# A change to a kernel

A Trainium2 kernel in raw Bass. Each change is traced through the code before it is run; then its result is given, and at the end why.

## The inputs

From the reference program:

~~~python
D_MODEL = 1024
BATCH = 1
SEQ = 256
DEPTH = 1
CHUNK = 64
Q_BLOCK = 128
A_HEADS = 8
A_HEAD_DIM = D_MODEL // 16
A_WIDTH = A_HEADS * A_HEAD_DIM
POOL_WINDOWS = (2, 4, 8, 16)
POOL_GROUPS = len(POOL_WINDOWS)
POOL_WIDTH = D_MODEL // 4
POOL_GROUP_DIM = POOL_WIDTH // POOL_GROUPS
CONV_WIDTH = D_MODEL // 4
CONV_K = 3
N_BRANCH = 3
MIX_WIDTH = A_WIDTH + POOL_WIDTH + CONV_WIDTH
D_FF = 4 * D_MODEL
RMS_EPS = 1e-6
NEG_INF = -1e30
IN_COLS = 3 * A_WIDTH + A_HEADS + POOL_WIDTH + 3 * CONV_WIDTH + N_BRANCH * D_MODEL
MIX_WIDTH_2 = D_MODEL
HEAD_DIM = 64
A_WIDTH_2 = D_MODEL // 4
B_WIDTH = D_MODEL // 2
C_WIDTH = D_MODEL // 4
A_HEADS_2 = A_WIDTH_2 // HEAD_DIM
B_HEADS = B_WIDTH // HEAD_DIM
C_GROUPS = C_WIDTH // HEAD_DIM
IN_COLS_2 = 2 * A_WIDTH_2 + 3 * B_WIDTH + 2 * C_WIDTH
CHUNK_2 = 128
MOBA_BLOCK = 256
MOBA_TOPK = 3
Q_BLK = 64
CONV_WIDTH_2 = 31
MEM_LEN = 256
X_HEADS = 4
X_HEAD_DIM = D_MODEL // X_HEADS
D_FF_2 = 4 * D_MODEL
EPS = 1e-6
def setup_inputs(seed=0):
    out = dict(first_inputs(seed))
    for name, value in second_inputs(seed + 1).items():
        if name != "x":
            out[name + "_2"] = value
    return out
def setup_inputs(seed=0):
    import zlib
    import numpy as np
    out = dict(_drawn_inputs(seed))
    spreads = {}
    factors = {'g_mix_post': 2.904,
     'g_ff_pre': 2.889,
     'g_ff_post': 3.222,
     'b_f': 64.0,
     'pool_scale': 2.904,
     'gate_ln_g_2': 14.076,
     'gate_ln_b_2': 35.165,
     'b_s_2': 25.903,
     'b_dw_2': 3.026,
     'conv_gn_b_2': 20.365,
     'conv_gn_g_2': 4.137,
     'post_ffn_g_2': 2.732}
    for name, (base, spread) in spreads.items():
        noise = np.random.default_rng([zlib.crc32(name.encode()), seed]).standard_normal(out[name].shape)
        drawn = base * np.exp(spread * noise) if base else spread * noise
        out[name] = __import__('jax').numpy.asarray(drawn.astype(out[name].dtype))
    for name, factor in factors.items():
        out[name] = (out[name] * factor).astype(out[name].dtype)
    return out
~~~

## The kernel

This version passes the check below. Parts that the changes do not touch are left out, as marked.

~~~python
from contextlib import ExitStack
import numpy as np
import concourse.bass as bass
import concourse.mybir as mybir
from concourse.alu_op_type import AluOpType as ALU
F32 = mybir.dt.float32
F32R = mybir.dt.float32r
ACT = mybir.ActivationFunctionType
AX = mybir.AxisListType
P = 128
D = 1024
S = 256
NT = S // P
KD = D // P
UK = 2
# ... lines 16 to 35 left out
W_DW, W_CONV, C_POOL, C_BDW, C_GNG, C_GNB, C_LNG, C_LNB = (COL_AT[n] for n in (
# ... lines 37 to 104 left out
def as_f32(ap):
    return ap.bitcast(F32)
# ... lines 107 to 112 left out
        self.sem, self.base = sem, base
    def at(self, n):
        return self.sem, self.base + n
# ... lines 116 to 122 left out
class Turn:
    NAMES = ("norm_squares", "norm_rstd", "normed", "turned", "turned_hi", "turned_lo", "norm_made")
    def __init__(self, shared, scaled_first, halves=(1, 1), made=0):
# ... lines 126 to 129 left out
        self.turned = shared.stage("turned", KD // 2)
        self.hi = shared.stage("turned_hi", KD)
        self.lo = shared.stage("turned_lo", KD)
        self.made = shared.stage("norm_made", made)
# ... lines 134 to 148 left out
class FeedForward:
    NAMES = ("hidden_out", "hidden_taken", "hidden_squared", "hidden_hi", "hidden_made")
    def __init__(self, shared, u0):
# ... lines 152 to 155 left out
        self.hi = shared.stage("hidden_hi", 2 * FF_STEPS)
        self.made = shared.stage("hidden_made", FF_STEPS)
class Attention:
    NAMES = ("scores", "logits_read", "logit_max", "exp", "exp_recip", "prob", "prob_turned", "probT",
             "attended", "attended_hi", "attended_br")
    def __init__(self, shared):
        (self.scores, self.logits, self.max, self.exp, self.recip, self.prob, self.turned, self.probT, self.out,
         self.br_hi, self.br) = (shared.stage(name, 4) for name in self.NAMES)
class Signals:
    def __init__(self, new):
# ... lines 166 to 178 left out
        self.ident_ok, self.upper_ok, self.mask_ok, self.dist_ok, self.consts_ok, self.wsT_ok, self.pad_zero = (
            new("ident_ok"), new("upper_f32_ok"), new("mask_ok"), new("dist_ok"), new("consts_ok"), new("wsT_ok"),
# ... lines 181 to 186 left out
        self.ff1t, self.in2t = Turn(turns, True, halves=(1, 2), made=KD), Turn(turns, True)
# ... lines 188 to 219 left out
        self.gate_shift, self.ws_sums, self.gate_rows = new("gate_shift"), new("w_s_row_sums"), new("gate_rows")
# ... lines 221 to 229 left out
class Memory:
    def __init__(self, nc, ctx):
# ... lines 232 to 234 left out
        self.hi = sb("hi_ring", [RING, UK, UN], F32R)
        self.lo = sb("lo_ring", [RING, UK, UN], F32R)
        with nc.sbuf_tensor("ada_ring", [P, 2, UK, UN], F32) as ada_raw, nc.sbuf_tensor("ada_acc", [P, 4, UN], F32) as acc:
# ... lines 238 to 241 left out
        with nc.sbuf_tensor("h_f32", [P, KD, S], F32) as h_f32:
            self.h_f32 = h_f32[:, :, :]
        self.mem_k_lo = sb("mem_k_lo", [KD, S], F32R)
        self.h_both = sb("h_hi_lo", [KD, 2, S], F32R)
        self.h_hi, self.h_lo = self.h_both[:, :, 0, :], self.h_both[:, :, 1, :]
        self.br_hi = sb("branch_hi", [KD, S], F32R)
        self.br_lo = sb("branch_lo", [KD, S], F32R)
        with nc.sbuf_tensor("mem_k", [P, KD, S], F32) as mem_k:
# ... lines 250 to 264 left out
        self.ones = sb("ones", [P])
# ... lines 266 to 270 left out
        self.adacol = sb("ada_cols", [32])
# ... lines 272 to 286 left out
        self.ws_T = sb("w_s_T", [4, P])
        self.bs_row = sb("b_s_rows", [2, P])
        self.banks = ctx.enter_context(nc.psum_tensor("bank", [P, 8, UN], F32))
        self.bank = [self.banks[:, b, :] for b in range(8)]
# ... lines 291 to 309 left out
        self.hid = self.h_f32[:, 0:4]
# ... lines 311 to 325 left out
    def chunk_ps(self, k):
        return self.bank[4 + k // 2][:, (k % 2) * S:(k % 2) * S + S]
# ... lines 328 to 337 left out
        self.engine, self.sem, self.n = engine, sem, 0
# ... lines 339 to 382 left out
        load(u)
        for a in range(ADA_FIRST, ADA_UNITS):
            if ada_at(a) == u + 1:
                load_ada(a)
    for tt in range(NT):
        for n in range(2):
            cs = slice(n * UN, n * UN + UN)
            sp.wait_ge(*s.post_ff2.x.at(2 * tt + n + 1))
            sp.dma_start(out[0][tt * P:tt * P + P, cs], m.x[:, tt, cs]).then_inc(s.out_done, DMA)
    sp.wait_ge(s.out_done, 2 * NT * DMA)
def act_program(nc, t, m, s):
    act = nc.scalar
    own = Own(act, s.act_own)
    bank, cols, stat, mix, gates = m.bank, m.cols, m.stat, m.mix, m.gates
    def hi(u):
        if u >= UNITS:
            return
        act.wait_ge(s.raw_in[m.slot(u)], (u // RING + 1) * DMA)
        if u >= RING:
            act.wait_ge(s.used, u - (RING - 1))
        act.copy(m.hi[:, m.slot(u)], m.raw[:, m.slot(u)]).then_inc(s.hi_done, 1)
    def after(u):
        hi(u + RING)
    def square_sum(turn, tt, src, junk=m.junk):
        act.activation(junk, src[:, tt, :], ACT.Square, accum_out=stat[:, tt:tt + 1]).then_inc(turn.squares.sem, 1)
        act.wait_ge(*turn.squares.at(tt + 1))
    def scale_rows(turn, tt, src, dst):
        act.wait_ge(*turn.rstd.at(tt + 1))
        act.activation(dst[:, tt, :], src[:, tt, :], ACT.Copy,
                       scale=stat[:, 4 + tt:5 + tt]).then_inc(turn.normed.sem, 1)
    def gain_hi(turn, gain, dst, pairs=range(KD // 2), ps=m.chunk_ps, single=None):
        for b in pairs:
            act.wait_ge(*turn.turned.at(b + 1))
            for k in (2 * b, 2 * b + 1):
# ... lines 417 to 426 stand in the diff
            for k in (2 * b, 2 * b + 1):
                own.then(act.activation(m.h_f32[:, k, :], src(k), ACT.Identity, bias=shift[:, k:k + 1],
                                        scale=gain[:, k:k + 1]))
                act.copy(m.h_hi[:, k, :], m.h_f32[:, k, :]).then_inc(turn.hi.sem, 1)
    def take_half(u_end, b, dst, sem):
        act.wait_ge(s.used, u_end)
        act.copy(dst, bank[b][:, :]).then_inc(sem, 1)
    def take_hi(u_end, b0, dst, sem):
        act.wait_ge(s.used, u_end)
        for i in range(2):
            act.copy(pair(dst, 2 * i), bank[b0 + i][:, :]).then_inc(sem, 1)
    def take_values(u_end, b0, n):
        act.wait_ge(s.used, u_end)
        for i in range(2):
            act.copy(m.mem_v[:, i, n * UN:n * UN + UN], bank[b0 + i][:, :]).then_inc(s.mem_values, 1)
    def load_row(dst, name, sem, c0=0):
        act.dma_start(dst, t[name][0:1, c0:c0 + D].broadcast_to([P, D])).then_inc(sem, DMA)
    def post_square(post, n, tt, b):
        i = 20 + 2 * tt + n
        act.activation(m.junk[:, tt * UN:tt * UN + UN], bank[b][:, :], ACT.Square,
                       accum_out=stat[:, i:i + 1]).then_inc(post.squares.sem, 1)
        act.wait_ge(*post.squares.at(post.nth(n, tt)))
    def post_squares(post, n, banks, u_end):
        act.wait_ge(s.used, u_end)
        for tt in range(NT):
            post_square(post, n, tt, banks[tt])
    def exponentials(a, g, soft):
        act.wait_ge(*a.max.at(g + 1))
        _, negmx, rsum = m.pair_stats(g)
        for e, tt, c0, c1 in parts():
            i = 2 * e + tt
            ins = act.activation(soft[:, e, c0:c1], soft[:, e, c0:c1], ACT.Exp, bias=negmx[:, i:i + 1], scale=0.125,
                                 accum_out=rsum[:, i:i + 1])
        ins.then_inc(a.exp.sem, 1)
    def normalize(a, g, soft):
        act.wait_ge(*a.recip.at(g + 1))
        _, _, rsum = m.pair_stats(g)
        for e, tt, c0, c1 in parts():
            i = 2 * e + tt
            ins = act.activation(soft[:, e, c0:c1], soft[:, e, c0:c1], ACT.Copy, scale=rsum[:, i:i + 1])
        ins.then_inc(a.prob.sem, 1)
    def take_both(a, g, b, turned):
        act.wait_ge(*a.turned.at(g + 1))
        act.copy(turned, m.banks[:, b:b + 2, 0:384]).then_inc(a.probT.sem, 1)
    def attended_hi(a, g, b, tile, n=1):
        act.wait_ge(*a.out.at(g + 1))
        act.copy(m.br_hi[:, tile:tile + n].rearrange("p a s -> p (a s)"), bank[b][:, 0:n * S]).then_inc(a.br_hi.sem, 1)
# ... lines 474 to 479 left out
    for tt in range(NT):
        scale_rows(s.xm, tt, m.x, m.norm)
    for b in (1, 2, 3):
        act.wait_ge(*s.xm.turned.at(b + 1))
        act.copy(pair(m.h_f32, 2 * b), bank[4 + b][:, :]).then_inc(s.x_turned, 1)
    hi(0)
    def affine_quarter(q):
# ... lines 487 to 489 left out
        affine_hi(s.xm, m.adacol[:, 8:16], m.adacol[:, 0:8], (q,), (lambda k: m.h_f32[:, k, :]) if q else m.chunk_ps)
    affine_quarter(0)
    for q in range(RING - 1):
        u = RING * q
        if q == 0:
            hi(u + 1)
        hi(u + 2)
        act.wait_ge(s.used, u + 1)
        act.copy(m.v_more[q - 1] if q else m.v_tok[:, 0, :], bank[4][:, :]).then_inc(s.v_part, 1)
        hi(u + 3)
        hi(u + 4)
        hi(u + 5)
# ... lines 502 to 510 left out
    act.activation(m.tmp16[:, 0, :], m.tmp16[:, 1, :], ACT.Ln, bias=1.0).then_inc(s.fl_ln, 1)
# ... lines 512 to 516 left out
        for g, at in enumerate(ATT1_AT):
# ... lines 518 to 530 left out
    for c in range(6):
        for j in range(RING):
# ... lines 533 to 542 left out
            if 4 <= i < 4 + TAPS3:
                k = i - 4
                act.wait_ge(s.conv_in, 1)
                for tile in range(2):
                    at = W_CONV + 2 * k + tile
                    ins = act.activation(m.conv_taps[k][:, tile, :], m.pad_u[:, tile, k:k + S], ACT.Copy,
                                         scale=cols[:, at:at + 1])
                ins.then_inc(s.conv_tap, 1)
            if i == 13:
                act.wait_ge(s.mixers_ps, 1)
                act.wait_ge(s.conv_ok, 1)
                act.activation(m.br_hi[:, 4, :], bank[7][:, 0:S], ACT.Copy, scale=cols[:, C_POOL:C_POOL + 1])
                act.activation(m.br_hi[:, 5, :], bank[7][:, S:2 * S], ACT.Copy,
                               scale=cols[:, C_POOL + 1:C_POOL + 2]).then_inc(s.mixers_hi, 1)
                act.copy(m.br_hi[:, 6:8, :], m.conv_y1).then_inc(s.mixers_hi, 1)
# ... lines 558 to 562 left out
    def merged_hi(n):
        for i in range(2):
            act.wait_ge(s.merged_turned, 2 * n + i + 1)
            act.copy(two(m.h_hi, 4 * n + 2 * i), m.merged_ps(n, i)).then_inc(s.merged_hi, 1)
    for j in range(2 * RING):
        after(BRANCH + j)
        if j < NT:
            if j == 0:
                act.wait_ge(s.mem_in, DMA)
                act.wait_ge(*s.att1.scores.at(4))
            square_sum(s.mem, j, m.mem, m.kT[:, :, :].rearrange("p a s -> p (a s)"))
        elif j < 2 * NT:
            scale_rows(s.mem, j - NT, m.mem, m.mem)
        if j == RING + 1:
            merged_hi(0)
    for j in range(RING):
        if j == 1:
            merged_hi(1)
        if j == RING - 1:
            post_squares(s.post1, 0, OUT_BANKS[0], OUT + RING)
        after(OUT + j)
        if j in (1, 2):
            gain_hi(s.mem, cols[:, G_MEM:G_MEM + KD], m.memT_hi, range(2 * j - 2, 2 * j))
    act.wait_ge(*s.post1.ahead.at(1))
    post_square(s.post1, 1, 0, OUT_BANKS[1][0])
    after(OUT + RING)
    after(OUT + RING + 1)
    act.wait_ge(s.ff_cols, 2)
    act.wait_ge(*s.post1.x.at(1))
    square_sum(s.ff1t, 0, m.x)
    act.wait_ge(s.used, OUT + 2 * RING)
    post_square(s.post1, 1, 1, OUT_BANKS[1][1])
    after(OUT + RING + 2)
    after(OUT + RING + 3)
# ... lines 597 to 603 stand in the diff
    def feed_forward(f, post, beside=None):
        def hidden_hi(j, w2_end, tile0):
            if w2_end is not None:
                act.wait_ge(s.used, w2_end)
            for i in range(2):
                act.wait_ge(*f.squared.at(2 * j + i + 1))
                act.copy(pair(m.br_hi, tile0 + 2 * i), pair(m.hid, 2 * i)).then_inc(f.hi.sem, 1)
        def hidden_out(j, u_end, banks):
            act.wait_ge(s.used, u_end)
            if j:
                act.wait_ge(*f.made.at(j))
            for i in range(2):
                if j:
                    ins = act.copy(m.hid[:, 2 * i:2 * i + 2, :], m.banks[:, banks[i]:banks[i] + 2, S:2 * S])
                else:
                    ins = act.copy(pair(m.hid, 2 * i), bank[banks[0] + i][:, :])
                ins.then_inc(f.out.sem, 1)
        u = f.u0
        for q in range(RING):
            after(u + q)
        hidden_out(0, u + RING, FF_LEAD)
        hidden_hi(0, None, 0)
        u += RING
        for i in range(FF_STEPS - 1):
            last = i == FF_STEPS - 2
            for q in range(RING):
                after(u + q)
            hidden_out(i + 1, u + RING, FF_BANKS if i else FF_NEXT)
            if last:
                hidden_hi(i + 1, None, 4)
            for q in range(RING):
                after(u + RING + q)
                if beside:
                    beside(i, q)
# ... lines 638 to 660 left out
    gain_hi(s.in2t, cols[:, G_MIX2:G_MIX2 + KD], m.h_hi)
# ... lines 662 to 670 left out
    for u0, dst, sem, b0 in ((Q2, m.qT, s.q2_out, 2), (K2, m.kT, s.k2_out, 0)):
# ... lines 672 to 678 left out
    def follow(step):
# ... lines 680 to 690 left out
        if step == 10:
            act.wait_ge(s.gate_shift, 1)
            for tt in range(NT):
                v = m.vg[:, tt, :]
                act.activation(v, v, ACT.Identity, bias=m.gate_stat[:, 4 + tt:5 + tt],
                               scale=m.gate_stat[:, 6 + tt:7 + tt]).then_inc(s.v_normed, 1)
# ... lines 697 to 705 left out
        if step == 17:
            act.wait_ge(s.conv_scaled, 1)
            for tile in range(2):
                ins = act.activation(m.conv_y2[:, tile, :], m.conv_y2[:, tile, :], ACT.Silu,
                                     bias=cols[:, C_GNB + tile:C_GNB + tile + 1],
                                     scale=cols[:, C_GNG + tile:C_GNG + tile + 1])
# ... lines 712 to 715 left out
    for j in range(RING):
        if j == 0:
            act.wait_ge(s.used, MEM_K1 + 2)
            act.copy(pair(m.mem_k_hi, 6), bank[2][:, :]).then_inc(s.mem_keys_hi, 1)
# ... lines 720 to 750 left out
    gain_hi(s.xqt, cols[:, G_X2:G_X2 + KD], m.h_hi)
# ... lines 752 to 756 left out
    def cross_exponentials(h):
        act.wait_ge(*s.cross.max.at(h + 1))
        _, negmx, rsum = m.head_stats(h)
        for tt in range(NT):
            ins = act.activation(m.cross_prob[h][:, tt, :], bank[4 + h % 2][:, tt * S:tt * S + S], ACT.Exp,
                                 bias=negmx[:, tt:tt + 1], scale=m.r_logit[:, tt:tt + 1], accum_out=rsum[:, tt:tt + 1])
        ins.then_inc(s.cross.exp.sem, 1)
    def cross_turned(h):
        act.wait_ge(*s.cross.turned.at(h + 1))
        act.copy(m.probT[:, h % 2, :], bank[6][:, :]).then_inc(s.cross.probT.sem, 1)
# ... lines 767 to 806 left out
    gain_hi(s.ff2t, cols[:, G_FF2:G_FF2 + KD], m.h_hi, single=0)
# ... lines 808 to 810 left out
def dve_program(nc, m, s):
    dve = nc.vector
    own = Own(dve, s.dve_own)
    bank, cols, stat, mix, gates = m.bank, m.cols, m.stat, m.mix, m.gates
    ada_ops = [0]
    def lo(u):
# ... lines 817 to 819 left out
        dve.tensor_tensor(m.lo[:, m.slot(u)], m.raw[:, m.slot(u)], as_f32(m.hi[:, m.slot(u)]),
                          ALU.subtract).then_inc(s.lo_done, 1)
# ... lines 822 to 835 left out
            if a in (ADA_FIRST, ADA_FIRST + KD):
                dve.wait_ge(s.mix_cols_ps, RING)
            if a == ADA_FIRST + 2 * KD:
                dve.wait_ge(s.gate_row_ps, 1)
            ins = dve.tensor_scalar(acc, w, m.silu_c[:, 0:1], None, ALU.mult)
        else:
            if k == 0:
                dve.wait_ge(s.ada_used, a)
            else:
                own.wait()
            ins = dve.scalar_tensor_tensor(out=acc, in0=w, scalar=m.silu_c[:, kc:kc + 1], in1=acc, op0=ALU.mult,
                                           op1=ALU.add)
        if k == 0 and n == 1:
            own.mark(ins)
        else:
            ins.then_inc(s.ada_used, 1)
    def ada_beside(u):
        if any(ada_at(a) == u for a in range(ADA_FIRST, ADA_UNITS)):
            ada()
    def after(u):
        lo(u + RING)
        ada_beside(u + RING)
    def scale_rows(turn, tt, src):
        dve.wait_ge(*turn.rstd.at(tt + 1))
        w = D // turn.halves[tt]
        for c in range(0, D, w):
            dve.tensor_scalar(m.norm[:, tt, c:c + w], src[:, tt, c:c + w], stat[:, 4 + tt:5 + tt], None,
                              ALU.mult).then_inc(turn.normed.sem, 1)
    def gain_lo(turn, gain, dst_hi, dst_lo, pairs=range(KD // 2), ps=m.chunk_ps, single=None):
        for b in pairs:
            for k in (2 * b, 2 * b + 1):
                dve.wait_ge(*turn.hi.at(k + 1 if b == single else 2 * b + 2))
                dve.scalar_tensor_tensor(out=dst_lo[:, k, :], in0=ps(k), scalar=gain[:, k:k + 1],
                                         in1=as_f32(dst_hi[:, k, :]), op0=ALU.mult,
# ... lines 870 to 880 stand in the diff
        for b in pairs:
            for k in (2 * b, 2 * b + 1):
                shifted_lo(turn, k)
    def take_half(u_end, b, dst, sem):
        dve.wait_ge(s.used, u_end)
        dve.tensor_copy(dst, bank[b][:, :]).then_inc(sem, 1)
    def take_lo(hi_done, b0, hi, dst, sem, n=0):
        for i in range(2):
            dve.wait_ge(hi_done, n + i + 1)
            dve.tensor_tensor(pair(dst, 2 * i), bank[b0 + i][:, :], as_f32(pair(hi, 2 * i)), ALU.subtract).then_inc(sem, 1)
    def keys_lo(n, k):
        dve.wait_ge(s.mem_keys_hi, n + 1)
        dve.tensor_tensor(pair(m.mem_k_lo, k), bank[2][:, :], as_f32(pair(m.mem_k_hi, k)), ALU.subtract).then_inc(s.mem_keys, 1)
    def ada_columns(ps_ok, done, b, n, at, b_at, gain=None):
        dve.wait_ge(ps_ok, 8)
        dve.tensor_tensor(m.adacol[:, at:at + n], bank[b][:, 0:n], cols[:, B_ADA + b_at:B_ADA + b_at + n],
                          ALU.add).then_inc(done, 1)
        if gain is not None:
            dve.wait_ge(done, 1)
            last = m.adacol[:, at + n - KD:at + n]
            dve.scalar_tensor_tensor(out=last, in0=last, scalar=1.0, in1=cols[:, gain:gain + KD], op0=ALU.add,
                                     op1=ALU.mult).then_inc(done, 1)
    def ada_row(ps_ok, rows_in, done, dst, b0):
        dve.wait_ge(ps_ok, 1)
        dve.wait_ge(rows_in, 2 * DMA)
        for i in range(2):
            cs = slice(i * UN, i * UN + UN)
            dve.tensor_tensor(dst[:, cs], dst[:, cs], bank[b0 + i][:, :], ALU.add).then_inc(done, 1)
            dve.wait_ge(done, 2 * i + 1)
            dve.tensor_tensor(dst[:, cs], dst[:, cs], m.rowtmp[:, cs], ALU.mult).then_inc(done, 1)
    def post_scale(post, n, tt, b, row, factor=None):
        dve.wait_ge(*post.squares.at(post.nth(n, tt)))
        cs = slice(n * UN, n * UN + UN)
        if factor is None:
# ... lines 915 to 951 left out
    def attended_lo(a, g, b, tile, n=1):
        dve.wait_ge(*a.br_hi.at(g + 1))
        flat = slice(tile, tile + n)
        dve.tensor_tensor(m.br_lo[:, flat].rearrange("p a s -> p (a s)"), bank[b][:, 0:n * S],
                          as_f32(m.br_hi[:, flat].rearrange("p a s -> p (a s)")), ALU.subtract).then_inc(a.br.sem, 1)
    def split_to_branch(src, tile, n, done):
        ks = slice(tile, tile + n)
        own.then(dve.tensor_copy(m.br_hi[:, ks, :], src))
        dve.tensor_tensor(m.br_lo[:, ks, :], src, as_f32(m.br_hi[:, ks, :]), ALU.subtract).then_inc(done, 1)
    dve.wait_ge(s.cols_in, DMA)
    dve.wait_ge(s.silu_ok, 1)
    def norm_columns(q, b):
# ... lines 964 to 966 left out
        dve.tensor_tensor(quarter(m.adacol, 0), bank[b][:, 0:4].rearrange("p (a b) -> p a b", b=2),
                          quarter(cols, B_ADA), ALU.add).then_inc(s.mix_cols, 1)
        dve.wait_ge(s.mix_cols, 2 * q + 1)
        scale = m.adacol[:, 8 + 2 * q:10 + 2 * q]
        dve.scalar_tensor_tensor(out=scale, in0=scale, scalar=1.0, in1=cols[:, G_MIX + 2 * q:G_MIX + 2 * q + 2],
# ... lines 972 to 983 left out
    dve.tensor_tensor(m.lo[:, 0, 0, :], m.raw[:, 0, 0, :], as_f32(m.hi[:, 0, 0, :]), ALU.subtract).then_inc(s.lo_first, 1)
    norm_columns(0, 0)
    dve.tensor_tensor(m.lo[:, 0, 1, :], m.raw[:, 0, 1, :], as_f32(m.hi[:, 0, 1, :]), ALU.subtract).then_inc(s.lo_done, 1)
    ada()
    shifted_lo(s.xm, 0)
    ada()
    shifted_lo(s.xm, 1)
    for q in range(RING - 1):
        u = RING * q
        if q == 0:
            lo(u + 1)
        for _ in range(2 * UK if q else UK):
            ada()
        lo(u + 2)
        for _ in range(UK):
            ada()
        lo(u + 3)
        for _ in range(UK):
            ada()
        lo(u + 4)
        norm_columns(q + 1, 4)
        lo(u + 5)
# ... lines 1006 to 1034 left out
    own.then(dve.tensor_tensor(lf, m.tmp16[:, 2, :], m.tmp16[:, 0, :], ALU.subtract))
# ... lines 1036 to 1038 left out
    def attention1(step):
        if step == 1:
# ... lines 1041 to 1046 left out
            dve.scalar_tensor_tensor(out=m.key_sums[rows, :], in0=as_f32(m.key_round[rows, :]),
# ... lines 1048 to 1051 left out
        for g, at in enumerate(ATT1_AT):
# ... lines 1053 to 1057 left out
        for g, at in enumerate(ATT1_AT):
# ... lines 1059 to 1065 left out
    for c in range(6):
        for j in range(RING):
# ... lines 1068 to 1075 left out
            if i == 13:
                dve.wait_ge(s.mixers_hi, 1)
                for tile in range(2):
                    ins = dve.scalar_tensor_tensor(out=m.br_lo[:, 4 + tile, :], in0=bank[7][:, tile * S:tile * S + S],
                                                   scalar=cols[:, C_POOL + tile:C_POOL + tile + 1],
                                                   in1=as_f32(m.br_hi[:, 4 + tile, :]), op0=ALU.mult, op1=ALU.subtract)
                ins.then_inc(s.mixers_br, 1)
                dve.wait_ge(s.mixers_hi, 2)
                dve.tensor_tensor(m.br_lo[:, 6:8, :], m.conv_y1, as_f32(m.br_hi[:, 6:8, :]),
                                  ALU.subtract).then_inc(s.mixers_br, 1)
    def merged_lo(n):
        for i in range(2):
            k = 4 * n + 2 * i
            dve.wait_ge(s.merged_hi, 2 * n + i + 1)
            dve.tensor_tensor(two(m.h_lo, k), m.merged_ps(n, i), as_f32(two(m.h_hi, k)),
                              ALU.subtract).then_inc(s.merged_lo, 1)
    for n in range(2):
        for br, (units, banks) in enumerate(zip(((0, 1), (2,), (3,)), BRANCH_BANKS[n])):
            for j in units:
                u = BRANCH + RING * n + j
                if j == units[-1]:
                    dve.wait_ge(s.used, u + 1)
                    dve.wait_ge(s.gates_out, 12)
                    for i, b in enumerate(banks):
                        g = pair(gates, KD * br + 4 * n + 2 * i)
                        dve.tensor_tensor(g if br else pair(m.h_f32, 4 * n + 2 * i), g, bank[b][:, :],
                                          ALU.mult).then_inc(s.gated, 1)
                    for i in range(2 if br else 0):
                        dve.wait_ge(s.gated, 6 * n + 2 * br + i + 1)
                        if br == 2:
                            dve.wait_ge(s.merged_two, 2 * n + i + 1)
                        acc = pair(m.h_f32, 4 * n + 2 * i)
                        dve.tensor_tensor(acc, acc, pair(gates, KD * br + 4 * n + 2 * i),
                                          ALU.add).then_inc(s.merged_sum if br == 2 else s.merged_two, 1)
                after(u)
                if n and j == 1:
                    merged_lo(0)
    for j in range(RING):
        if j in (2, 3):
            gain_lo(s.mem, cols[:, G_MEM:G_MEM + KD], m.memT_hi, m.memT_lo, range(2 * j - 4, 2 * j - 2))
        if j == RING - 1:
            for tt in range(NT):
                post_scale(s.post1, 0, tt, OUT_BANKS[0][tt], m.rows[:, 0, :])
        if j == 1:
            merged_lo(1)
        if j == 1:
            ada_columns(s.ff_cols_ps, s.ff_cols, 3, 8, 24, 32, G_FF)
        after(OUT + j)
    post_scale(s.post1, 1, 0, OUT_BANKS[1][0], m.rows[:, 0, :])
    post_add(s.post1, 0, D)
    after(OUT + RING)
    after(OUT + RING + 1)
    scale_rows(s.ff1t, 0, m.x)
# ... lines 1129 to 1136 stand in the diff
        if k:
            shifted_lo(s.ff1t, k - 1)
        if k == KD // 2:
            after(MEM_KE)
    shifted_lo(s.ff1t, KD - 1)
    after(MEM_KE + 1)
    keys_lo(0, 4)
    dve.wait_ge(s.ws_sums, 1)
    dve.wait_ge(s.small_in, SMALL_LOADS * DMA)
    for tile in range(2):
        row = m.bs_row[:, tile, :]
        ins = dve.scalar_tensor_tensor(out=row, in0=bank[3][:, tile * P:tile * P + P],
                                       scalar=cols[:, C_LNB + tile:C_LNB + tile + 1], in1=row, op0=ALU.mult, op1=ALU.add)
    ins.then_inc(s.gate_rows, 1)
    def gate_row(step, q):
        if (step, q) == (5, 1):
            ada_row(s.ff_row_ps, s.ff_rows_in, s.ff_row, m.rows[:, 1, :], 0)
    def feed_forward(f, post, row, width, beside=None):
        def take_hidden(j, banks):
            if j:
                for i in range(2):
                    dve.wait_ge(*f.out.at(2 * j + i + 1))
                    h = m.hid[:, 2 * i:2 * i + 2, :]
                    dve.tensor_tensor(h, h, m.banks[:, banks[i]:banks[i] + 2, 0:S],
                                      ALU.add).then_inc(f.taken.sem, 1)
            for i in range(2):
                dve.wait_ge(*(f.taken.at(2 * j + i - 1) if j else f.out.at(i + 1)))
                h = pair(m.hid, 2 * i)
                dve.scalar_tensor_tensor(out=h, in0=h, scalar=0.0, in1=h, op0=ALU.max,
                                         op1=ALU.mult).then_inc(f.squared.sem, 1)
        def hidden_lo(j, tile0):
            for i in range(2):
                dve.wait_ge(*f.hi.at(2 * j + i + 1))
                ins = dve.tensor_tensor(pair(m.br_lo, tile0 + 2 * i), pair(m.hid, 2 * i),
                                        as_f32(pair(m.br_hi, tile0 + 2 * i)), ALU.subtract)
            ins.then_inc(f.made.sem, 1)
        u = f.u0
        for q in range(RING):
            after(u + q)
        take_hidden(0, FF_LEAD)
        hidden_lo(0, 0)
        u += RING
# ... lines 1179 to 1209 left out
    for tt in range(NT):
        scale_rows(s.in2t, tt, m.x)
    after(MEM_K0 + 1)
    after(MEM_K0 + 2)
    gain_lo(s.in2t, cols[:, G_MIX2:G_MIX2 + KD], m.h_hi, m.h_lo)
# ... lines 1215 to 1257 left out
    def gate_mix():
        dve.wait_ge(s.gate_mix_ps, 1)
        dve.wait_ge(s.gate_rows, 1)
# ... lines 1261 to 1273 left out
    def follow(step):
# ... lines 1275 to 1293 left out
        if step == 13:
            dve.wait_ge(s.conv_mean_ps, 1)
            dve.tensor_tensor(conv2, conv2, bank[5][:, :], ALU.subtract).then_inc(s.conv_cen, 1)
# ... lines 1297 to 1335 left out
    gain_lo(s.xqt, cols[:, G_X2:G_X2 + KD], m.h_hi, m.h_lo)
# ... lines 1337 to 1392 left out
    gain_lo(s.ff2t, cols[:, G_FF2:G_FF2 + KD], m.h_hi, m.h_lo, range(0, 2), single=0)
    after(FF2 - 2)
    gain_lo(s.ff2t, cols[:, G_FF2:G_FF2 + KD], m.h_hi, m.h_lo, range(2, 4))
# ... lines 1396 to 1398 left out
def pool_program(nc, t, m, s):
# ... lines 1400 to 1441 left out
    then_sem(pool.memset(m.ones[:, :], 1.0), s.ones_ok, 1)
# ... lines 1443 to 1455 left out
    own.then(pool.memset(as_f32(m.pick[:, :]), 0.0))
    own.then(pool.memset(as_f32(m.key_sums[:, :]), 0.0))
# ... lines 1458 to 1475 left out
    load_small(m.ws_T[:, :, :], t["w_s_T"])
# ... lines 1477 to 1482 left out
    then_sem(pool.affine_select(out=m.ws_T[:, :, :], in_=m.ws_T[:, :, :], compare_op=ALU.is_ge, fill=0.0, base=0,
                                pattern=[[0, 4], [1, P]], channel_multiplier=-1), s.wsT_ok, 1)
# ... lines 1485 to 1487 left out
    for tile in range(2):
# ... lines 1489 to 1493 left out
        for step in range(2 * tile + 2):
            shift = 2 ** step
            rows = slice(64, P) if step == 2 * tile + 1 else slice(0, P)
            dst = bufs[step % 2]
            own.then(pool.tensor_tensor(dst[rows, shift:padw + S], src[rows, shift:padw + S],
                                        src[rows, 0:padw + S - shift], ALU.add))
# ... lines 1500 to 1502 left out
        for rows, buf in ((slice(0, 64), low), (slice(64, P), src)):
            own.then(pool.tensor_tensor(m.pooled[rows, tile, :], buf[rows, padw:padw + S], m.rcount[rows, tile, :],
                                        ALU.mult))
            ins = pool.tensor_tensor(m.pooled[rows, tile, :], m.pooled[rows, tile, :], mix[rows, tile, :], ALU.subtract)
# ... lines 1507 to 1522 left out
    for tt in range(NT):
        post_rstd(s.post1, tt)
        norm_tile(s.ff1t, tt)
# ... lines 1526 to 1532 left out
    then_sem(rstd(stat[:, 8:16], stat[:, 8:16], stat[:, 16:24], 1), s.conv_rstd, 1)
    post_rstds(s.post2)
    norm_both(s.xqt)
    then_sem(pool.tensor_scalar(m.r_logit, m.r_token, 1.0 / 16, 1.0, ALU.mult, ALU.mult), s.r_logit, 1)
    for tt in range(NT):
        post_half(s.post_x, tt)
        post_rstd(s.post_x, tt)
    norm_both(s.ff2t)
    then_sem(pool.tensor_tensor(m.r2, m.r_token, m.r_token, ALU.mult), s.r2_ok, 1)
    own.then(pool.tensor_tensor(m.r4, m.r2, m.r2, ALU.mult))
    own.then(pool.tensor_scalar(m.r4, m.r4, 1.0 / D, 1.0, ALU.mult, ALU.mult))
    for tt in range(NT):
        post_half(s.post_ff2, tt, m.r4[:, tt:tt + 1])
        post_rstd(s.post_ff2, tt, m.r4[:, tt:tt + 1])
def pe_program(nc, m, s):
    pe = nc.tensor
    bank, mix = m.bank, m.mix
    free = {}
    def claim(*banks):
        for b in banks:
            if b in free:
                pe.wait_ge(*free.pop(b))
    def three_passes(out, a_hi, a_lo, b_hi, b_lo, start, stop):
        pe.matmul(out, a_hi, b_hi, start=start, stop=False, skip_group_check=True)
        pe.matmul(out, a_hi, b_lo, start=False, stop=False, skip_group_check=True)
        return pe.matmul(out, a_lo, b_hi, start=False, stop=stop, skip_group_check=True)
    def lead_features(u, k0, x_hi, x_lo, banks, first, last, turn):
        pe.wait_ge(s.lo_done, u + 1)
        slot = m.slot(u)
        for k in range(UK):
            pe.wait_ge(*turn.hi.at(k0 + k + 1))
            for f in range(4):
                fc = slice(f * P, f * P + P)
                out = bank[banks[f // 2]][:, (f % 2) * S:(f % 2) * S + S]
# ... lines 1567 to 1572 stand in the diff
                mm = pe.matmul(bank[banks[f // 2]][:, (f % 2) * S:(f % 2) * S + S], m.hi[:, slot, k, fc],
                               x_lo[:, k0 + k, :], start=False, stop=last and k == UK - 1, skip_group_check=True)
        return mm
    def lead_tokens(u, k0, x_hi, x_lo, outs, first, last, turn, claims=()):
        pe.wait_ge(s.lo_done if u else s.lo_first, u + 1)
        slot = m.slot(u)
        for k in range(UK):
            if k and not u:
                pe.wait_ge(s.lo_done, 1)
            pe.wait_ge(*turn.hi.at(k0 + k + 1))
            for tt in reversed(range(NT)):
                if k == 0 and claims:
                    claim(claims[tt])
                tok = slice(tt * P, tt * P + P)
                pe.matmul(outs[tt], x_hi[:, k0 + k, tok], m.hi[:, slot, k, :], start=first[tt] and k == 0, stop=False,
                          skip_group_check=True)
                pe.matmul(outs[tt], x_hi[:, k0 + k, tok], m.lo[:, slot, k, :], start=False, stop=False,
                          skip_group_check=True)
            pe.wait_ge(*turn.lo.at(k0 + k + 1))
            for tt in reversed(range(NT)):
                tok = slice(tt * P, tt * P + P)
                mm = pe.matmul(outs[tt], x_lo[:, k0 + k, tok], m.hi[:, slot, k, :], start=False,
                               stop=last[tt] and k == UK - 1, skip_group_check=True)
        return mm
    def unit_features(u, k0, x_hi, x_lo, banks, first, last, tiles=4, beside=None):
        pe.wait_ge(s.lo_done, u + 1)
        slot = m.slot(u)
        for k in range(UK):
            for f in range(tiles):
                fc = slice(f * P, f * P + P)
                mm = three_passes(bank[banks[f // 2]][:, (f % 2) * S:(f % 2) * S + S], m.hi[:, slot, k, fc],
                                  m.lo[:, slot, k, fc], x_hi[:, k0 + k, :], x_lo[:, k0 + k, :],
                                  first and k == 0 and f % 2 == 0, last and k == UK - 1)
                if beside:
                    beside(tiles * k + f)
        return mm
    def unit_both(u, k0, x_both, tops, first, last):
# ... lines 1610 to 1612 left out
        for k, f, fc, b in tiles:
            pe.matmul(b, m.hi[:, slot, k, fc], x_both[:, k0 + k].rearrange("p a s -> p (a s)"), start=first and k == 0,
                      stop=False, skip_group_check=True)
        for k, f, fc, b in tiles:
            mm = pe.matmul(b[:, 0:S], m.lo[:, slot, k, fc], x_both[:, k0 + k, 0, :], start=False,
                           stop=last and k == UK - 1, skip_group_check=True)
        return mm
    def unit_tokens(u, k0, x_hi, x_lo, outs, first, last, cols=slice(0, UN), start_first=True, beside=None,
# ... lines 1621 to 1623 left out
        for k in range(UK):
            for tt in tiles:
                tok = slice(tt * P, tt * P + P)
                mm = three_passes(outs[tt], x_hi[:, k0 + k, tok], x_lo[:, k0 + k, tok], m.hi[:, slot, k, cols],
                                  m.lo[:, slot, k, cols], first[tt] and k == 0 and (start_first or tt == 0),
# ... lines 1629 to 1632 left out
    def tall_features(u, j, x_hi, x_lo, b):
        pe.wait_ge(s.lo_done, u + 1)
        hi, lo = m.tall(m.hi, u), m.tall(m.lo, u)
        for k in range(2 * UK):
            for f in range(2):
                fc = slice(f * P, f * P + P)
                mm = three_passes(bank[b][:, f * S:f * S + S], hi[:, k, fc], lo[:, k, fc], x_hi[:, 2 * UK * j + k, :],
# ... lines 1640 to 1651 left out
    def transposes(turn, src, tt, chunks, ps=m.chunk_ps):
        for k in chunks:
            ins = pe.transpose(ps(k)[:, tt * P:tt * P + P], src[:, tt, k * P:k * P + P], m.ident[:, :])
            if tt == NT - 1 and k % 2:
                ins.then_inc(turn.turned.sem, 1)
    def keep_busy(n):
        if n:
            claim(0)
        for _ in range(n):
            pe.matmul(bank[0][:, :], m.h_hi[:, 0, 0:P], m.h_both[:, 0].rearrange("p a s -> p (a s)"), start=True, stop=True)
    def turn_normed(turn, ahead=None):
# ... lines 1663 to 1670 left out
    def turn_x(turn, post, idle=0):
# ... lines 1672 to 1678 left out
    def ada_column(slot, b, i, done):
        pe.matmul(bank[b][:, i:i + 1], m.ada_acc[:, slot + i // 4, i % 4 * P:i % 4 * P + P], m.ones[:, 0:1], start=True,
                  stop=True, skip_group_check=True).then_inc(done, 1)
    def ada_columns(slot, slabs, b):
        for i in range(slabs):
            for j in range(4):
                mm = pe.matmul(bank[b][:, 4 * i + j:4 * i + j + 1], m.ada_acc[:, slot + i, j * P:j * P + P],
                               m.ones[:, 0:1], start=True, stop=True, skip_group_check=True)
        return mm
    def ada_row(slot, b0):
        claim(b0, b0 + 1)
        for i in range(2):
            row = m.ada_late[:, i * UN:i * UN + UN] if slot is None else m.ada_acc[:, slot + i, :]
            mm = pe.matmul(bank[b0 + i][:, :], m.ones[:, :], row, start=True, stop=True)
        return mm
    def memory_slab(u, n, b0, after=None, beside=None):
# ... lines 1695 to 1705 left out
    def run_up(n):
        for _ in range(n):
            pe.matmul(bank[1][:, 0:S], m.ones[:, :], m.x[:, 0, 0:S], start=True, stop=True)
# ... lines 1709 to 1714 left out
    for b in range(4):
        free[4 + b] = s.xm.hi.at(2)
# ... lines 1717 to 1722 left out
        free[b] = s.mix_cols, 2 * q + 1
# ... lines 1724 to 1728 left out
    def forget_logits(i):
# ... lines 1730 to 1733 left out
        for k in (2 * (i % 4), 2 * (i % 4) + 1):
            mm = pe.matmul(bank[4][:, tt * NH:tt * NH + NH], m.h_f32[:, k, tt * P:tt * P + P], m.w_fl[:, k, :],
# ... lines 1736 to 1739 left out
    def cumulative():
# ... lines 1741 to 1746 left out
        pe.matmul(b[:, NH:2 * NH], m.ones[:, :], m.nlogf8[:, 0, 0, :], start=True, stop=False)
# ... lines 1748 to 1752 left out
        free[6], free[7] = (s.cum_out, 1), (s.key_sums, 1)
    norm_columns(0, 0)
    run_up(3)
    for q in range(RING):
        for j, i in enumerate(FIRST_SLABS):
# ... lines 1758 to 1760 left out
            if i == 2:
                lead_tokens(u, UK * q, m.h_hi, m.h_lo, (bank[4][:, :], bank[5][:, :]), (True, q == 0),
                            (True, q == RING - 1), s.xm, (4, 5)).then_inc(s.used, 1)
                free[4] = (s.v_part, q + 1) if q < RING - 1 else (s.v_sum, q)
            else:
# ... lines 1766 to 1768 left out
                features(u, q, m.h_hi, m.h_lo, 2 * i, beside=beside)
            if u == 13:
                free[0] = free[1] = s.q_out, 2
    free[5] = s.v_sum, 4
    free[2] = free[3] = s.k_out, 2
    free[6] = free[7] = s.mixA_out, 2
# ... lines 1775 to 1783 left out
        free[banks[0]] = free[banks[1]] = a.logits.at(g + 1)
# ... lines 1785 to 1787 left out
        mm = pe.matmul(bank[banks[e]][:, c0:c1], m.pick[:, head:head + 1].to_broadcast([P, P]),
                       m.key_sums[:, 0:c1 - c0], start=False, stop=True, skip_group_check=True)
        if i == 3:
            scored(a, g, banks, mm)
    def turn_prob(a, g, banks, soft):
# ... lines 1793 to 1797 left out
        ins.then_inc(a.turned.sem, 1)
        free[banks[0]] = free[banks[1]] = a.probT.at(g + 1)
    def attend(a, g, b, turned):
        claim(b)
        pe.wait_ge(*a.probT.at(g + 1))
        for e in range(2):
            vc = slice((2 * g + e) * DH, (2 * g + e) * DH + DH)
            o = bank[b][64 * e:64 * e + 64]
            pT = turned[:, e, :]
# ... lines 1807 to 1810 left out
        free[b] = a.br.at(g + 1)
    def beside1(step):
        here = ATT1_AT.index(step) if step in ATT1_AT else None
        turn = ATT1_AT.index(step - 5) if step - 5 in ATT1_AT else None
        turned = ATT1_AT.index(step - 6) if step - 6 in ATT1_AT else None
        if here is None and turn is None and turned is None:
            return None
        def beside(i):
            if i == 0 and turned is not None:
                if turned == 0:
                    pe.wait_ge(s.v_sum, 4)
                attend(s.att1, turned, 6, m.turned1[turned])
# ... lines 1823 to 1857 left out
    for j in range(RING):
        features(MIX_B + j, j, m.h_hi, m.h_lo, 0, beside=beside1(j))
        attention1(j)
    free[0] = free[1] = s.mixB_out, 2
    for c in range(6):
        b0 = 2 * ((c + 1) % 2)
        claim(b0, b0 + 1)
        for j in range(RING):
            i = RING * c + j
            tokens(GATES + i, UK * j, m.h_hi, m.h_lo, b0, j == 0, j == RING - 1,
# ... lines 1868 to 1883 left out
    def turn_merged(n, tt):
# ... lines 1885 to 1887 left out
        for c in range(4):
            ins = pe.transpose(m.merged_ps(n, c // 2)[:, c % 2, tt * P:tt * P + P],
                               pair(m.h_f32, 4 * n + 2 * tt)[:, c * P:c * P + P], m.ident[:, :])
# ... lines 1891 to 1913 left out
    for j in range(RING):
        pe.wait_ge(s.merged_lo, j + 1)
        tokens(OUT + j, UK * j, m.h_hi, m.h_lo, OUT_BANKS[0][0], j == 0, j == RING - 1,
# ... lines 1917 to 1919 left out
        if j in (1, 2):
# ... lines 1921 to 1924 left out
            free[2 * j + 2], free[2 * j + 3] = s.mem.lo.at(4 * j - 2), s.mem.lo.at(4 * j)
    claim(*OUT_BANKS[1])
    for tt in range(NT):
        for j in range(RING):
            mm = tile_of(tt, OUT + RING + j, UK * j, m.h_hi, m.h_lo, OUT_BANKS[1][0], j == 0, j == RING - 1)
# ... lines 1930 to 1934 left out
        free[OUT_BANKS[n][tt]] = s.post1.scaled.at(s.post1.nth(n, tt))
# ... lines 1936 to 1941 left out
    def feed_forward(f, t, post, beside=None):
        def second_slab(step, tile0):
            pe.wait_ge(*f.made.at(step + 1))
# ... lines 1945 to 1951 left out
        u = f.u0
        claim(0, 1)
        for q in range(RING):
            leading(u + q, q, m.h_hi, m.h_lo, FF_LEAD[0], t)
        u += RING
        claim(2, 3, 4, 5, 6, 7)
        for i in range(FF_STEPS - 1):
            if i:
                claim(0, 1, 2, 3)
                pe.wait_ge(*f.taken.at(2 * i))
            for q in range(RING):
                unit_both(u + q, UK * q, m.h_both, FF_BANKS if i else FF_NEXT, q == 0, q == RING - 1).then_inc(s.used, 1)
            u += RING
            second_slab(i, 0)
            u += RING
        if post.order is BY_HALF:
            second_slab(FF_STEPS - 1, 4)
        else:
            pe.wait_ge(*f.made.at(FF_STEPS))
            for tt in range(NT):
                for q in range(RING):
                    mm = tile_of(tt, u + q, 4 + UK * (q % 2), m.br_hi, m.br_lo, 4 + 2 * (q // 2), False, q % 2 == 1)
                    if tt == 1:
                        mm.then_inc(s.used, 1)
                    elif q % 2:
                        mm.then_inc(post.ahead.sem, 1)
        for n, tt in BY_HALF:
            free[4 + 2 * n + tt] = post.scaled.at(post.nth(n, tt))
        for b in range(4):
            free[b] = f.taken.at(2 * FF_STEPS - 2)
    def early_keys(tt):
        if tt == 0:
            claim(2)
            pe.wait_ge(*s.mem.lo.at(KD))
# ... lines 1986 to 1999 stand in the diff
    def turn_in2(i):
        if i in (1, 2):
            tt = i - 1
            if tt == 0:
                claim(4, 5, 6, 7)
            pe.wait_ge(*s.in2t.normed.at(tt + 1))
            transposes(s.in2t, m.norm, tt, range(KD))
            for b in range(4):
                free[4 + b] = s.in2t.lo.at(2 * b + 2)
    memory_slab(MEM_K0, 0, 2, beside=turn_in2)
    claim(0, 1)
    for j in range(RING):
        leading(GLU2 + j, j, m.h_hi, m.h_lo, 0, s.in2t)
    free[0], free[1] = (s.glu, 1), (s.glu_sig, 1)
    claim(2, 3)
    for j in range(RING):
        features(Q2 + j, j, m.h_hi, m.h_lo, 2)
    free[2] = free[3] = s.q2_out, 2
    claim(0, 1)
    for j in range(RING):
        features(K2 + j, j, m.h_hi, m.h_lo, 0)
    free[0] = free[1] = s.k2_out, 2
    def pair_banks(g):
        return (4, 5) if g % 2 == 0 else (6, 7)
    def scores2(g):
        claim(*pair_banks(g))
        if g == 0:
            pe.wait_ge(s.q2_out, 2)
            pe.wait_ge(s.k2_out, 2)
        scores(s.att2, g, pair_banks(g))
    def turn2(g):
        turn_prob(s.att2, g, pair_banks(g), m.soft2[g])
    def attend2(g):
        attend(s.att2, g, (7, 6, 4, 6)[g], m.turned2[g])
    def gate_mix():
        claim(2)
        pe.wait_ge(s.v_normed, 2)
        pe.wait_ge(s.wsT_ok, 1)
        for h in range(4):
            for tt in range(NT):
                c0 = (h // 2) * S + tt * P
                mm = pe.matmul(bank[2][64 * (h % 2):64 * (h % 2) + 64, c0:c0 + P], m.vg[:, tt, h * 64:h * 64 + 64],
                               m.ws_T[:, h, :], start=True, stop=True)
        mm.then_inc(s.gate_mix_ps, 1)
        free[2] = s.gate_mixed, 1
# ... lines 2045 to 2058 left out
        free[5] = s.conv_var, 1
# ... lines 2060 to 2069 left out
        free[5] = s.conv_scaled, 1
# ... lines 2071 to 2096 left out
    for j in range(RING):
        first, last = j == 0, j == RING - 1
        unit_features(GELU2 + j, UK * j, m.h_hi, m.h_lo, (0,), first, last, tiles=2)
        unit_tokens(GELU2 + j, UK * j, m.h_hi, m.h_lo, (bank[1][:, 0:S], bank[1][:, S:2 * S]), (first,) * NT, (last,) * NT,
# ... lines 2101 to 2105 left out
    for j in range(RING):
        tokens(V2 + j, UK * j, m.h_hi, m.h_lo, 2, j == 0, j == RING - 1)
# ... lines 2108 to 2123 left out
    def turn_xq(j):
        if j == 1:
            turn_x(s.xqt, s.post2)
            for b in range(4):
                free[4 + b] = s.xqt.lo.at(2 * b + 2)
# ... lines 2129 to 2141 left out
        free[b] = s.cross.exp.at(h + 1)
    def cross_turn(h):
# ... lines 2144 to 2149 left out
        ins.then_inc(s.cross.turned.sem, 1)
        free[6] = s.cross.probT.at(h + 1)
# ... lines 2152 to 2160 left out
        free[7] = s.cross.br.at(h + 1)
# ... lines 2162 to 2176 left out
    for c in range(2):
        b0 = 2 - 2 * c
        claim(b0, b0 + 1)
        for j in range(RING):
            if c == 0:
                leading(XQ + j, j, m.h_hi, m.h_lo, b0, s.xqt)
            else:
                features(XQ + RING + j, j, m.h_hi, m.h_lo, b0)
# ... lines 2185 to 2206 left out
    for b in range(4):
        free[4 + b] = s.ff2t.lo.at(2 * b + 2)
# ... lines 2209 to 2242 left out
~~~

## The check

Each version is built for the chip and then run in the instruction-level simulator with its race detector on. The run must end, and the outputs must be finite and agree with the reference within bounds. A version can fail by a data race, a semaphore race, a deadlock, NaN or inf, wrong values, a read of memory that it has not written, or a refusal by the build. The simulator fills memory that was never written with NaN and refuses most reads of bytes that still belong to an earlier tile.

## Change 1, to the kernel above

~~~diff
--- before.py
+++ after.py
@@ -417,10 +417,12 @@
                 if b == single and k % 2:
                     act.wait_ge(*turn.lo.at(k))
                 act.activation(dst[:, k, :], ps(k), ACT.Copy, scale=gain[:, k:k + 1]).then_inc(turn.hi.sem, 1)
-    def shifted_hi(turn):
+    def shifted_hi(turn, gain, shift):
         for k in range(KD):
-            act.wait_ge(*turn.made.at(k + 1))
-            act.copy(m.h_hi[:, k, :], m.h_f32[:, k, :]).then_inc(turn.hi.sem, 1)
+            if k % 2 == 0:
+                act.wait_ge(*turn.turned.at(k // 2 + 1))
+            act.activation(m.h_hi[:, k, :], m.chunk_ps(k), ACT.Identity, bias=shift[:, k:k + 1],
+                           scale=gain[:, k:k + 1]).then_inc(turn.hi.sem, 1)
     def affine_hi(turn, gain, shift, pairs=range(KD // 2), src=m.chunk_ps):
         for b in pairs:
             act.wait_ge(*turn.turned.at(b + 1))
@@ -597,7 +599,7 @@
     act.wait_ge(*s.post1.x.at(2))
     square_sum(s.ff1t, 1, m.x)
     after(MEM_KE)
-    shifted_hi(s.ff1t)
+    shifted_hi(s.ff1t, m.adacol[:, 24:32], m.adacol[:, 16:24])
     after(MEM_KE + 1)
     act.copy(pair(m.mem_k_hi, 4), bank[2][:, :]).then_inc(s.mem_keys_hi, 1)
     load_row(m.rows[:, 0, :], "post_mix_g_2", s.post_mix_row_in)
@@ -870,11 +872,11 @@
                                          op1=ALU.subtract).then_inc(turn.lo.sem, 1)
     def shifted(turn, gain, shift, k):
         if k % 2 == 0:
-            dve.wait_ge(*turn.turned.at(k // 2 + 1))
+            dve.wait_ge(*turn.hi.at(k + 2))
         dve.tensor_scalar(m.h_f32[:, k, :], m.chunk_ps(k), gain[:, k:k + 1], shift[:, k:k + 1], ALU.mult,
                           ALU.add).then_inc(turn.made.sem, 1)
     def shifted_lo(turn, k):
-        dve.wait_ge(*turn.hi.at(k + 1))
+        dve.wait_ge(*turn.made.at(k + 1))
         dve.tensor_tensor(m.h_lo[:, k, :], m.h_f32[:, k, :], as_f32(m.h_hi[:, k, :]),
                           ALU.subtract).then_inc(turn.lo.sem, 1)
     def affine_lo(turn, pairs):
@@ -1129,8 +1131,8 @@
     post_scale(s.post1, 1, 1, OUT_BANKS[1][1], m.rows[:, 0, :])
     post_add(s.post1, 1, D)
     after(OUT + RING + 2)
+    scale_rows(s.ff1t, 1, m.x)
     after(OUT + RING + 3)
-    scale_rows(s.ff1t, 1, m.x)
     dve.wait_ge(s.ff_cols, 2)
     for k in range(KD):
         shifted(s.ff1t, m.adacol[:, 24:32], m.adacol[:, 16:24], k)
@@ -1567,6 +1569,7 @@
                 pe.matmul(out, m.hi[:, slot, k, fc], x_hi[:, k0 + k, :], start=first and k == 0 and f % 2 == 0, stop=False,
                           skip_group_check=True)
                 pe.matmul(out, m.lo[:, slot, k, fc], x_hi[:, k0 + k, :], start=False, stop=False, skip_group_check=True)
+        for k in range(UK):
             pe.wait_ge(*turn.lo.at(k0 + k + 1))
             for f in range(4):
                 fc = slice(f * P, f * P + P)
@@ -1986,14 +1989,16 @@
         tall_features(MEM_KE + tt, tt, m.memT_hi, m.memT_lo, 2)
         if tt:
             free[2] = s.mem_keys, 1
-            claim(3)
-            pe.wait_ge(s.wsT_ok, 1)
-            for h in range(4):
-                mm = pe.matmul(bank[3][64 * (h % 2):64 * (h % 2) + 64, h // 2 * P:h // 2 * P + P], m.ones[:, 0:64],
-                               m.ws_T[:, h, :], start=True, stop=True)
-            mm.then_inc(s.ws_sums, 1)
-            free[3] = s.gate_rows, 1
+    def spatial_sums():
+        claim(3)
+        pe.wait_ge(s.wsT_ok, 1)
+        for h in range(4):
+            mm = pe.matmul(bank[3][64 * (h % 2):64 * (h % 2) + 64, h // 2 * P:h // 2 * P + P], m.ones[:, 0:64],
+                           m.ws_T[:, h, :], start=True, stop=True)
+        mm.then_inc(s.ws_sums, 1)
+        free[3] = s.gate_rows, 1
     turn_normed(s.ff1t, early_keys)
+    spatial_sums()
     for b in range(4):
         free[4 + b] = s.ff1t.lo.at(2 * b + 2)
     feed_forward(s.ff1, s.ff1t, s.post_ff1, gate_row)
~~~

### Trace

1. Hunks, in order.
   - `shifted_hi` (ScalarE) takes gain and shift. It waits `turn.turned` instead of `turn.made`, reads banks 4–7 through `m.chunk_ps(k)` and writes `m.h_hi`.
   - Its one printed call passes `m.adacol[:, 24:32]` and `m.adacol[:, 16:24]`.
   - `shifted` (VectorE) waits `turn.hi.at(k + 2)` at even k instead of `turned`. `shifted_lo` waits `turn.made.at(k + 1)` instead of `turn.hi.at(k + 1)`.
   - `scale_rows(s.ff1t, 1, m.x)` moves ahead of `after(OUT + RING + 3)`.
   - `lead_features` is split into two k loops, hi passes first, then the `x_lo` passes.
   - The bank 3 sums leave `early_keys` and become `spatial_sums()`, called after `turn_normed`.

2. `shifted_hi`, run for `s.ff1t`. At k=0 it waits turned 1, then writes `h_hi` chunks 0 and 1 from bank 4, each incrementing `turn.hi`. At k=4 it waits turned 3 and reads bank 6. At k=6 it waits turned 4 and reads bank 7, and hi ends 8 above its base.
   Is the activation legal? It has a PSUM input, [P,1] bias and scale operands, and an SBUF F32R output. `affine_hi` writes `m.h_f32` with the same function and operand kinds, and `gain_hi` writes an F32R destination straight from `ps(k)`. The Trainium skill's PSUM page lets ScalarE read PSUM at any dtype.
   Are the columns ready? `act.wait_ge(s.ff_cols, 2)` stands earlier in the ACT program, before `square_sum(s.ff1t, 0, m.x)`. `ada_columns(..., s.ff_cols, 3, 8, 24, 32, G_FF)` increments `ff_cols` once for the sum and once for the gain, so both slices are final at 2. Closed.

3. Do ScalarE and VectorE now meet in one bank during ff1t? The PSUM page says two engines on one bank and quadrant at once raise a collision, reads against reads included. VectorE's `shifted` at k=0 waits hi 2, which means ScalarE has finished both chunks of bank 4. At k=4 it waits hi 6, after both chunks of bank 6; at k=6 it waits hi 8. The odd k rides on the even wait in the same queue. ScalarE never returns to a bank after its second chunk, so the reads are ordered by `dve.wait_ge(*turn.hi.at(k + 2))`.

4. `shifted_lo` for ff1t. The loop issues `shifted(k)`, then `shifted_lo(k - 1)`. `shifted_lo(0)` waits made 1, which `shifted(0)` increments on the same engine, and `m.h_hi[:, 0, :]` is covered by the hi 2 wait already passed. In the middle, `shifted_lo(3)` waits made 4, and hi 4 was waited at k=2. At the last, `shifted_lo(7)` waits made 8, and hi 8 was waited at k=6. ff1t holds: `made=KD` reserves eight counts and `shifted` supplies eight.

5. Who else calls `shifted_lo`? Two printed places outside ff1t. `affine_lo(turn, pairs)` calls `shifted_lo(turn, k)`, and the opening of the VectorE program reads `ada()`, `shifted_lo(s.xm, 0)`, `ada()`, `shifted_lo(s.xm, 1)`. Both now wait `made`. Does anything increment `made` for `s.xm`?
   The producer of the xm chunks is `affine_hi`. After its `turned` wait it runs `own.then(act.activation(m.h_f32[:, k, :], ...))`, then `act.copy(m.h_hi[:, k, :], m.h_f32[:, k, :]).then_inc(turn.hi.sem, 1)`. The first goes through ACT's own semaphore and the second increments `turn.hi`. Neither touches `turn.made`.
   The only printed increment of `made` in a Turn is in `shifted`, and its only printed call is with `s.ff1t`, in the `for k in range(KD)` loop much later in the VectorE program.

6. What number does `s.xm.made.at(1)` ask for? `Turn.__init__` has `made=0` by default and `self.made = shared.stage("norm_made", made)`; `at` returns `self.sem, self.base + n`. The shared names suggest one semaphore over all turns, with each base starting where the earlier reservation ended. The line that builds `s.xm` is left out. Under the default its made base is 0 and the wait is `norm_made >= 1`. With a reservation the value asked is still base + 1, and `affine_hi` would still add nothing.
   Could another engine supply the count? The printed ff1t accounting is exact, eight increments for `made=KD`, and the old `shifted_hi` waited those same eight. No printed line outside `shifted` adds to it.

7. Follow VectorE to the wait. It does `lo_first`, `norm_columns(0, 0)`, `lo_done`, one `ada()`, then meets `dve.wait_ge(norm_made, 1)` in `shifted_lo(s.xm, 0)`. The first `norm_made` increment is by `shifted(s.ff1t, ..., 0)`, behind this wait in the same in-order instruction stream. VectorE waits for its own later instruction.
   The rest stops behind it. PE in `lead_tokens(u=0, ...)` takes its hi products, then `pe.wait_ge(*turn.lo.at(k0 + k + 1))` needs `s.xm.lo` at 1, which only `shifted_lo` increments. `s.used` never reaches 1, so ScalarE stops at `act.wait_ge(s.used, u + 1)` in its q=0 trip. No engine can bring ff1t forward. This is a hang at the very start, independent of timing.

8. Does a data race come first? With the hi wait gone, `shifted_lo(s.xm, 0)` would read `m.h_hi` and `m.h_f32` without a printed order against ScalarE. That subtraction is never issued, because the wait ahead of it is never met, so this access does not occur.

9. The moved `scale_rows`. It waits `turn.rstd.at(2)`, whose sources are ScalarE's `square_sum(s.ff1t, 1, m.x)` and Pool's work. The square sum needs `post1.x` at 2, which `post_add(s.post1, 1, D)` gives just before. ScalarE issues `after(OUT + RING + 3)` before that square sum, and its `hi` waits on raw loads and `used`, while VectorE's `lo` of the same unit comes only after `scale_rows`. PE's `turn_normed` lines are left out; no cycle shows in the printed ones.

10. `lead_features`. For u with `k0`, hi at `k0 + 1` and `k0 + 2` are waited in the first loop, then lo at both in the second. The `start` flag falls on k=0, even f, in the first loop; the `x_lo` products accumulate with `start=False`, and `stop` falls on k=UK-1 in the second loop. The sum has the same terms. As VectorE now produces lo only after hi for both chunks of a bank, waiting for both hi values first does not block it.

11. `spatial_sums`. `claim(3)`, `wsT_ok` and the four matmuls move together with the `ws_sums` increment and the `free[3]` entry. VectorE waits `ws_sums` after `shifted_lo(s.ff1t, KD - 1)` and `keys_lo(0, 4)`, while PE needs only the end of `turn_normed` to reach the sums. Feed-forward claims bank 3 later, and `gate_rows` frees it. No fault shows here.

12. Weighing. The ff1t path is consistent on the printed lines. The shared helper `shifted_lo` is still used by `s.xm`, whose hi path gives `hi` but never `made`, so VectorE blocks on a count it would itself produce much later. This is certain on every schedule and precedes everything else touched. The forecast is a deadlock during the first projection; the remaining doubt is the unseen construction of `s.xm`.

Verdict before the run: it deadlocks (chance of passing: 3 in 100).

### Result

The version deadlocked.

~~~text
DeadlockException: Deadlock detected!
simulate(): machine quiescent with 15 timeline(s) still parked — deadlock:
  Core 0: DVE waits for an instruction of its own.
  Core 0: DVE is stuck at I-2022 (TensorTensor, kernel.py:880): norm_made (Sem148) is 0 and must be >= 1. DVE I-2519 (TensorScalarPtr, kernel.py:876) would add 1, but comes 294 instructions after this wait, on the same engine; 7 more instructions would add to it.
  Core 0: ACT is stuck at I-692 (TensorCopy, kernel.py:500): used (Sem106) is 0 and must be >= 1. PE I-3888 (Matmult, kernel.py:1597) would add 1, but comes 8
~~~

## Trying a fix

Steps 5 to 7 found this fault. DVE's I-2022 at line 880, in `shifted_lo`, is `s.xm`'s wait for norm_made 1; I-2519 at line 876 is `shifted`. ACT's line 500 follows, its text cut. Choosing the stage inside `shifted_lo` also mends `affine_lo`.

~~~diff
--- before.py
+++ after.py
@@ -877,5 +877,5 @@
                           ALU.add).then_inc(turn.made.sem, 1)
     def shifted_lo(turn, k):
-        dve.wait_ge(*turn.made.at(k + 1))
+        dve.wait_ge(*(turn.made if turn is s.ff1t else turn.hi).at(k + 1))
         dve.tensor_tensor(m.h_lo[:, k, :], m.h_f32[:, k, :], as_f32(m.h_hi[:, k, :]),
                           ALU.subtract).then_inc(turn.lo.sem, 1)
~~~

For `s.xm` the wait is again on `hi`, which `affine_hi` raises after writing both `h_f32` and `h_hi`. For `s.ff1t` it stays on `made`, already supplied by `shifted`, while that function's `hi` wait covers `h_hi`. No count changes. The remaining risk is a fault that the early stop hid, in the moved `scale_rows`, the split loops or `spatial_sums`, whose neighbours are partly left out; none shows in the printed lines. Chance of passing: 88 in 100.

The patched version passed the check.

The passing run confirms the wait as the fault and finds none in the moved `scale_rows`, the split loops or `spatial_sums`, though no run tested those hunks alone; the patched version was not run on a chip. The patch cures the fault. It gives up no part of the change and adds no order. The printed lines show no other place to mend.

## Why change 1 failed

The rule is from the code and the message: a wait passes only if enough increments to reach its count can run before it passes. Here every increment lies behind the wait on its own engine. Before the change, `shifted_lo` had `dve.wait_ge(*turn.hi.at(k + 1))`, and both turns met it: `affine_hi` and the old `shifted_hi` each increment `hi` after writing `m.h_hi`. A chip would hang too, as the Trainium skill's page on debugging hangs lists unsatisfiable semaphore waits as a cause (not run).

The trace in hindsight. The forecast was right. Steps 5 to 7 decided it: the callers of `shifted_lo` for `s.xm`, the missing `made` increment in `affine_hi`, and the producer queued behind the wait.

Step 2 is false in "so both slices are final at 2" as a conclusion from the quoted call. That call has `n` = 8 and `at` = 24, so its sum and its gain both write `m.adacol[:, 24:32]`. The writer of the shift slice `m.adacol[:, 16:24]` is not printed, so the printed lines do not show its order before ScalarE's read. The passing run of the patched version found no race there.

Step 10 is false in "VectorE now produces lo only after hi for both chunks of a bank". `gain_lo` with `single=0` for `s.ff2t` waits hi `k + 1` in bank pair 0, so lo 1 follows hi 1, while `gain_hi` holds hi 2 for lo 1. That chain waits on PE only for the transposes (`turned`), not for these products, so no block follows.

Step 6 left the base open, as the construction of `s.xm` is left out; the message settles it at 0. Step 9 rested on the left-out bodies of `post_add` and `turn_normed`; the passing run of the patched version settles its doubt in the simulator.

To carry over. When a shared helper's wait is moved to another semaphore, list every caller and find, for each, the instruction that increments that semaphore. Check that enough of these increments can run before the wait passes: they must not stand behind it on the same engine, nor depend on it through the waits of other engines.
